# A change to a kernel

A Trainium2 kernel in raw Bass. Each change is traced through the code before it is run; then its result is given, and at the end why.

## The inputs

From the reference program:

~~~python
D_MODEL = 1024
BATCH = 1
SEQ = 256
DEPTH = 2
DEC_BATCH = 8
DEC_SEQ = 4
PAST_LEN = 2048
PAGE_SIZE = 128
D_MIX = D_MODEL
D_A = D_MIX // 4
D_B = D_MIX // 4
D_C = D_MIX // 4
D_D = D_MIX - D_A - D_B - D_C
CONV_A_W = 31
CONV_C_W = 3
CHUNK = 128
N_HEADS_B = 4
HD_B = D_B // N_HEADS_B
POOL_WINDOWS = (2, 4, 8, 16)
N_POOL_GROUPS = 4
POOL_GC = D_D // N_POOL_GROUPS
POOL_PAST = 15
D_IN = 2 * D_A + 2 * D_B + 3 * D_C + D_D
SPLIT_POINTS = (D_A, 2 * D_A, 2 * D_A + D_B, 2 * D_A + 2 * D_B, 2 * D_A + 2 * D_B + D_C,
                2 * D_A + 2 * D_B + 2 * D_C, 2 * D_A + 2 * D_B + 3 * D_C)
D_FF = (7 * D_MODEL) // 2
N_EXPERTS = 8
TOP_K = 2
MOE_BLOCK = 128
N_DENSE = (DEPTH + 1) // 2
N_MOE = DEPTH // 2
ALPHA = (2.0 * DEPTH) ** 0.25
BETA = (8.0 * DEPTH) ** -0.25
LN_EPS = 1e-5
kernel_name = "hymba_conv_gmlp_pool_deepnorm_decode"
~~~

The reference program's inputs, by name, type and shape:

~~~text
x_prompt: float32 [1, 256, 1024]
x_sample: float32 [8, 4, 1024]
state_conv_a: float32 [2, 8, 30, 256]
state_conv_c: float32 [2, 8, 2, 256]
state_pool_d: float32 [2, 8, 15, 256]
ln_in_g: float32 [1024]
ln_in_b: float32 [1024]
w_in: float32 [2, 1024, 2048]
conv_a_w: float32 [2, 31, 256]
conv_a_b: float32 [2, 256]
ln_a_g: float32 [2, 256]
ln_a_b: float32 [2, 256]
ln_v_g: float32 [2, 256]
ln_v_b: float32 [2, 256]
w_s: float32 [2, 4, 128, 128]
b_s: float32 [2, 4, 128]
conv_c_w: float32 [2, 3, 256]
w_pool: float32 [2, 4, 64, 64]
pool_scale: float32 [2, 256]
w_out: float32 [2, 1024, 1024]
ln_mix_g: float32 [2, 1024]
ln_mix_b: float32 [2, 1024]
w_ff_gate: float32 [1, 1024, 3584]
w_ff_up: float32 [1, 1024, 3584]
w_ff_down: float32 [1, 3584, 1024]
w_router: float32 [1, 1024, 8]
w_e_gate: float32 [1, 8, 1024, 3584]
w_e_up: float32 [1, 8, 1024, 3584]
w_e_down: float32 [1, 8, 3584, 1024]
ln_ffn_g: float32 [2, 1024]
ln_ffn_b: float32 [2, 1024]
~~~

## The kernel

This version passes the check below. Parts that the changes do not touch are left out, as marked.

~~~python
from contextlib import ExitStack
import numpy as np
import concourse.bass as bass
from concourse import mybir
ALU = mybir.AluOpType
ACT = mybir.ActivationFunctionType
AX_X = mybir.AxisListType.X
F32 = mybir.dt.float32
F32R = mybir.dt.float32r
I32 = mybir.dt.int32
U32 = mybir.dt.uint32
P = 128
DEPTH, D_MODEL, SEQ, DEC_BATCH, DEC_SEQ = 2, 1024, 256, 8, 4
N_SAMPLE = DEC_BATCH * DEC_SEQ
TOKENS = SEQ + N_SAMPLE
KB = D_MODEL // P
# ... lines 17 to 20 left out
D_FF, N_EXPERTS = 3584, 8
# ... lines 22 to 24 left out
TT = 3
TC = TOKENS + 2
XW = 304
TILE_ROWS = [P, P, TOKENS - 2 * P]
SLOTS = 6
SPLIT = 3
FPC = 2
CH = KB * FPC * P
GROUPS = FB // FPC
GC = 512
# ... lines 35 to 40 stand in the diff
LEVELS = (TOKENS - 1) // W
CAND = LEVELS * N_EXPERTS
N_ITEMS = N_EXPERTS + MAX_EXTRA + 1
PAIRS = N_EXPERTS // 2
# ... lines 45 to 56 left out
Z_BLOCKS = [2, 3, 0, 1, 6, 7, 4, 5, 14, 15, 12, 13, 8, 9, 10, 11]
# ... lines 58 to 68 left out
    at = 2 * KB + layer * VEC_LAYER
# ... lines 70 to 75 left out
    at = 0
# ... lines 77 to 81 left out
def build(nc, t_in, t_out):
    ctx = ExitStack()
    with ctx:
        def sb(name, shape, dt=F32):
            return ctx.enter_context(nc.sbuf_tensor(name, shape, dt))
        def sem(name):
            return ctx.enter_context(nc.semaphore(name))
# ... lines 89 to 100 left out
        ext_at = (nc.sbuf_base + 31) // 32 * 32
# ... lines 102 to 104 left out
        assert ext_at + 2 * 4 * KB * W <= nc.sbuf_base
        work_at = (nc.sbuf_base + 31) // 32 * 32
        work = sb("work", [P, FB * TOKENS])
        assert nc.sbuf_base == work_at + 4 * FB * TOKENS
# ... lines 109 to 111 left out
        odd_at = nc.sbuf_base + (P - nc.sbuf_base) % 512
        ws_t = sb("ws_t", [P, DEPTH, HEADS, CHUNK])
        ws_s = sb("ws_s", [N_SAMPLE, DEPTH, HEADS, N_SAMPLE])
# ... lines 115 to 122 stand in the diff
        w_router = sb("w_router", [P, KB, N_EXPERTS])
        rstd_at = (nc.sbuf_base + 31) // 32 * 32
        rstd_bc = sb("rstd_bc", [P, TC])
        assert nc.sbuf_base == rstd_at + 4 * TC
        scat = nc.alloc_sbuf_tensor_at("scat0", [P, TOKENS], F32R, offset=rstd_at)
        var_tok = sb("var_tok", [P, TT])
        rstd_tok = sb("rstd_tok", [P, TT])
        minus_half = sb("minus_half", [P, TT])
# ... lines 131 to 137 stand in the diff
            v = buf[:, at:at + n]
            if len(dims) == 2:
# ... lines 140 to 143 left out
        at = 0
        acc_a_w, at = part(work, at, MB, TC)
        sig_w, at = part(work, at, MB, TC)
        gv_w, at = part(work, at, MB, TC)
        gu_w, at = part(work, at, MB, TC)
        cc_w, at = part(work, at, MB, TC)
        acc_a, sig, gv, gu, cc = (v[:, :, 0:TOKENS] for v in (acc_a_w, sig_w, gv_w, gu_w, cc_w))
        vn, at = part(work, at, MB, TOKENS)
        sq_s, at = part(work, at, MB, TOKENS)
        acc_c, at = part(work, at, MB, LEN_C)
        sum_a, at = part(work, at, MB, LEN_D)
        sum_b, at = part(work, at, MB, LEN_D)
        v_tok, at = part(work, at, TT, MB * P)
# ... lines 157 to 176 left out
        at = 0
        gate_e, at = part(work, at, 2, GC)
        sel_w, _ = part(bs[:, :, :, :].rearrange("p l b t -> p (l b t)"), 0, TT, W)
        def over_work(name, shape):
# ... lines 181 to 183 left out
            assert at <= FB * TOKENS
            return t
        h_tok_hi = over_work("h_tok_hi", [P, TT, D_MODEL])
        h_tok_lo = over_work("h_tok_lo", [P, TT, D_MODEL])
        sel = over_work("sel", [P, TT, 2 * W])
        at = 0
        def slots_of(x):
            flat = x[:, :, :].rearrange("p k t -> p (k t)")
            return flat[:, 0:2 * KB * W].rearrange("p (e k n) -> p e k n", e=2, k=KB)
        xs_hi, xs_lo = slots_of(x_hi), slots_of(x_lo)
# ... lines 194 to 199 stand in the diff
        a_hi = [v[:, 0:GB * W].rearrange("p (f n) -> p f n", f=GB) for v in (ad_hi, odd_hi)]
        a_lo = [v[:, 0:GB * W].rearrange("p (f n) -> p f n", f=GB) for v in (ad_lo, odd_lo)]
# ... lines 202 to 205 left out
        slot_gate, at = part(ybuf, at, 2)
        item_pos, at = part(ybuf, at, TT, N_ITEMS)
        item_gate, at = part(ybuf, at, TT, N_ITEMS)
        logit, at = part(ybuf, at, TT, N_EXPERTS)
        logit_t, at = part(ybuf, at, TOKENS)
        key, at = part(ybuf, at, TT, N_EXPERTS)
        hot1, at = part(ybuf, at, TT, N_EXPERTS)
        hot2, at = part(ybuf, at, TT, N_EXPERTS)
        chosen, at = part(ybuf, at, TT, N_EXPERTS)
        cand_pos, at = part(ybuf, at, TT, CAND)
        cand_gate, at = part(ybuf, at, TT, CAND)
        col, at = part(ybuf, at, 8, TT)
        counts, at = part(ybuf, at, N_EXPERTS)
        is_extra, at = part(ybuf, at, CAND)
        extra_rank, at = part(ybuf, at, CAND)
        picked, at = part(ybuf, at, MAX_EXTRA, CAND)
        tmp, at = part(ybuf, at, max(MAX_EXTRA, CAND) * CAND)
        tab_f, at = part(ybuf, at, 1 + MAX_EXTRA)
        assert at <= KB * TOKENS
        def const(name, dims=None):
            a, n = cst_at(name)
            v = cst[:, a:a + n]
            return v.rearrange("p (a b) -> p a b", a=dims) if dims else v
        ident = const("ident")
        before = const("before")
# ... lines 231 to 257 left out
        logits_ready, logits_out, logits_turned = sem("logits_ready"), sem("logits_out"), sem("logits_turned")
        h_turned, h_tok_hi_done, h_tok_lo_done = sem("h_turned"), sem("h_tok_hi_done"), sem("h_tok_lo_done")
# ... lines 260 to 265 stand in the diff
        table_ready, chosen_top = sem("table_ready"), sem("chosen_top")
        chunk_done = sem("chunk_done")
# ... lines 268 to 271 left out
        sel_ready, sel_w_ready, gathered = sem("sel_ready"), sem("sel_w_ready"), sem("gathered")
        x_hi_done, x_lo_done = sem("x_hi_done"), sem("x_lo_done")
        sel_turned, scat_ready = sem("sel_turned"), sem("scat_ready")
        e_silu, e_act, a_turned = sem("e_silu"), sem("e_act"), sem("a_turned")
        a_hi_done, a_lo_done = sem("a_hi_done"), sem("a_lo_done")
        y_lo_done, y_hi_done, scattered, added = (sem("y_lo_done"), sem("y_hi_done"), sem("scattered"),
                                            sem("added"))
# ... lines 279 to 288 left out
        for layer in range(DEPTH):
            for j, c in enumerate(Z_CHUNKS):
                stream.append((t_in["w_in"][layer, 0, c], z_ready, 16 * layer + FPC * (j + 1)))
            for j, c in enumerate(OUT_CHUNKS):
                whole.append(len(stream))
                done = (w_out_done, 3 * layer + j + 1) if j < 3 else (proj_ready, KB * (proj_uses + 1))
                stream.append((t_in["w_out"][layer, c, 0], *done))
            proj_uses += 1
            if layer == 0:
# ... lines 298 to 300 left out
                for g in range(GROUPS):
                    done = (down_chunk, FPC * (g + 1)) if g < GROUPS - 1 else (proj_ready, 8 * proj_uses + 8)
# ... lines 303 to 339 left out
        def _(sp):
# ... lines 341 to 370 left out
            n_items = sp.value_load(table[0:1, 0:1], min_val=N_EXPERTS, max_val=N_EXPERTS + MAX_EXTRA)
# ... lines 372 to 376 left out
            y_out = t_out["y_t"].rearrange("(k p) t -> p k t", p=P)
            for q in range(4):
                sp.wait_ge(ln_out, OUT_AT["ffn1"] + 2 * (q + 1))
                sp.dma_start(y_out[:, 2 * q:2 * q + 2, :], h[:, 2 * q:2 * q + 2, :]).then_inc(st_y, 16)
            sp.wait_ge(st_y, 64)
        @block.tensor
        def _(pe):
# ... lines 384 to 431 left out
            def w_parts(out, c, at, hi, lo, first, last):
                slot = cut_no(c) % SPLIT
# ... lines 434 to 437 left out
            def z_first_chunk(c0, i, norm=None):
                c = c0 + i
                slot = cut_no(c) % SPLIT
# ... lines 441 to 482 left out
            def z_block(layer, n, c0):
                if layer == 0 and n == 4:
                    c = c0 + n // FPC
                    slot, at = cut_no(c) % SPLIT, Z_BLOCKS[n] % FPC * P
# ... lines 487 to 593 left out
            def dense(c0, norm):
                first = [(which, f) for which in range(2) for f in range(FPC)]
                pe.wait_ge(lo_done, cut_no(c0) + 2)
                pe.wait_ge(bias_lo, DEFERRED.index("mix0") + 1)
                for k in range(KB):
# ... lines 599 to 601 left out
                    for which, f in first:
                        last = w_parts(bank[2 * f + which][:, 0:TC], c0 + which, k * FPC * P + f * P,
                                       x_hi[:, k, 0:TC], x_lo[:, k, 0:TC], k == 0, k == KB - 1)
                        if k == KB - 1:
                            last.then_inc(up_ready if which else gate_ready, 1)
# ... lines 607 to 691 left out
            def gather_pair(p, q, first=False):
# ... lines 693 to 701 left out
                last.then_inc(gathered, 1)
# ... lines 703 to 710 left out
            def turn_pair(p, q):
                pe.wait_ge(x_rows_in, 32 * p)
# ... lines 713 to 716 left out
                last.then_inc(gathered, 1)
            def gather_one(n, half):
                pe.wait_ge(sel_ready, PAIRS + n - N_EXPERTS + 1)
# ... lines 720 to 725 left out
                last.then_inc(gathered, 1)
            def parts(out, hi, lo, w_at, columns, first, last):
                slot = (CUT0 + w_at) % SPLIT
                for n, (x, w) in enumerate(((hi, w_hi), (hi, w_lo), (lo, w_hi))):
                    ins = mm(out, x, w[slot][:, columns], start=(first and n == 0), stop=(last and n == 2),
# ... lines 731 to 736 left out
            for q in range(4):
                if q >= 2:
# ... lines 739 to 750 stand in the diff
                        pe.wait_ge(lo_done, i * CPI + CUT0 + p + 1)
                        for k in range(KB // 2):
                            kk = half * (KB // 2) + k
                            last = parts(out, xs_hi[:, e, kk, :], xs_lo[:, e, kk, :], p, slice(k * GC, (k + 1) * GC),
                                         kk == 0, kk == KB - 1)
                        last.then_inc(chunk_done, 1)
                def turn(g):
                    pe.wait_ge(e_act, i * E_GROUPS + g + 1)
                    for f in range(GB):
                        last = nc.tensor.transpose(bank[6][:, f * W:(f + 1) * W], gate_e[:, g % 2, f * P:(f + 1) * P],
                                                   ident)
                    last.then_inc(a_turned, 1)
                def down(g, half):
# ... lines 764 to 766 left out
                    for f in range(GB // 2):
                        ff = half * (GB // 2) + f
                        for d in range(2):
                            at = f * D_MODEL + d * 512
                            last = parts(bank[4 + d][:, :], a_hi[g % 2][:, ff, :], a_lo[g % 2][:, ff, :], p,
# ... lines 772 to 784 stand in the diff
                        pe.wait_ge(e_act, i * E_GROUPS + g - 1)
# ... lines 786 to 791 stand in the diff
                    if g == E_GROUPS - 1:
                        turn(g)
                    down(g - 1, 1)
                if after == "pair":
                    turn_pair(x_next, 0)
                    turn_pair(x_next, 1)
                if after == "one":
                    gather_one(i + 1, 0)
                down(E_GROUPS - 1, 0)
                if after == "pair":
                    for q in (2, 3):
# ... lines 803 to 826 stand in the diff
                    out = bank[SCATTER_BANKS[d]][:, 0:TOKENS]
                    for q in of:
                        mm(out, y_hi[q][:, d, :], scat[q][:, :], start=(q == of[0]), stop=False)
# ... lines 830 to 842 stand in the diff
        def _(act):
            A = nc.scalar.activation
# ... lines 845 to 847 left out
            def ln_squares(name, x, sq):
                for b in range(LN_BLOCKS[name]):
                    act.wait_ge(ln_xc, LN_AT[name] + b + 1)
                    A(sq[:, b, :], x[:, b, :], ACT.Square).then_inc(ln_sq, 1)
# ... lines 852 to 865 left out
            def cut(c):
# ... lines 867 to 874 left out
                A(w_hi[n % SPLIT][:, :], ring[c % SLOTS][:, :], ACT.Copy).then_inc(hi_done, 1)
            def bias_parts(bias):
                A(x_hi[:, :, TOKENS:TOKENS + 1], vec[:, bias:bias + KB].unsqueeze(2), ACT.Copy).then_inc(bias_hi, 1)
            def scaled_hi(name, x, g, first=0, last=KB):
                for b in range(first, last):
                    act.wait_ge(ln_xc, LN_AT[name] + b + 1)
                    A(x_hi[:, b, 0:TOKENS], x[:, b, :], ACT.Copy, scale=vec[:, g + b:g + b + 1]).then_inc(in_hi_done, 1)
# ... lines 882 to 886 left out
            def mixer(layer, c0):
# ... lines 888 to 935 left out
                A(v_tok[:, 0:2, :], bank[6][:, :].rearrange("p (t n) -> p t n", t=2), ACT.Copy).then_inc(v_tok_act, 1)
                act.wait_ge(v_turned, 2 * layer + 2)
                A(v_tok[0:N_SAMPLE, 2, :], bank[7][0:N_SAMPLE, 0:MB * P], ACT.Copy).then_inc(v_tok_act, 1)
# ... lines 939 to 972 left out
            def hidden_hi(f):
# ... lines 974 to 976 left out
                A(ad_hi[:, f % 2 * TOKENS:(f % 2 + 1) * TOKENS], act_d[:, f, :], ACT.Copy).then_inc(act_hi_done, 1)
# ... lines 978 to 1007 left out
            for n, (t, half) in enumerate(TURNS):
# ... lines 1009 to 1012 left out
                A(h_tok_hi[0:rows, t, half * 512:(half + 1) * 512], bank[2 + 2 * t + half][0:rows, :],
                  ACT.Copy).then_inc(h_tok_hi_done, 1)
            act.wait_ge(route, 5)
            A(col[:, 2, :], col[:, 2, :], ACT.Exp).then_inc(exp_done, 1)
            def pair_hi(p, q):
                act.wait_ge(gathered, 4 * p + q + 1)
                A(xs_hi[:, :, 2 * q:2 * q + 2, :], bank[2 + q % 2][:, :].rearrange("p (k e n) -> p e k n", k=2, e=2),
                  ACT.Copy).then_inc(x_hi_done, 1)
            def tokens_hi(n, half):
                act.wait_ge(gathered, 4 * PAIRS + 2 * (n - N_EXPERTS) + half + 1)
                A(xs_hi[:, 1, 4 * half:4 * half + 4, :], bank[2 + half][:, :].rearrange("p (k n) -> p k n", k=4),
                  ACT.Copy).then_inc(x_hi_done, 1)
            for q in range(4):
# ... lines 1026 to 1032 stand in the diff
                            act.wait_ge(chunk_done, i * CPI + SPLIT + item_place["gate", g, 1] + 1)
                            if g >= 2:
                                act.wait_ge(a_turned, i * E_GROUPS + g - 1)
                            A(gate_e[:, g % 2, :], bank[2 * (g % 2)][:, :], ACT.Silu).then_inc(e_silu, 1)
                        if kind == "parts":
                            act.wait_ge(a_turned, i * E_GROUPS + g + 1)
                            A(a_hi[g % 2], bank[6][:, :].rearrange("p (f n) -> p f n", f=GB),
                              ACT.Copy).then_inc(a_hi_done, 1)
                    if CUT_AHEAD <= p < CPI:
                        item_arrived(act, i, p)
                        act.wait_ge(chunk_done, i * CPI + p + 1)
                        A(w_hi[(CUT0 + p) % SPLIT][:, :], ring[(START + p) % SLOTS][:, :], ACT.Copy).then_inc(hi_done, 1)
                if after == "pair":
                    pair_hi(x_next, 0)
                    pair_hi(x_next, 1)
                if after == "one":
                    tokens_hi(i + 1, 0)
                def cut_next():
                    for p in range(CUT_AHEAD):
                        item_arrived(act, i + 1, p)
                        act.wait_ge(chunk_done, i * CPI + CPI + p + 1)
                        A(w_hi[(CUT0 + p) % SPLIT][:, :], ring[(START + p) % SLOTS][:, :], ACT.Copy).then_inc(hi_done, 1)
                if n_items is None:
                    cut_next()
# ... lines 1057 to 1077 stand in the diff
            with act.Fori(N_EXPERTS - 1, n_items) as i:
                item(i, 1, "one", None, n_items)
            large_ln("ffn1", r, vec_at("ln_ffn_g", 1), vec_at("ln_ffn_b", 1))
        @block.vector
        def _(dve):
# ... lines 1083 to 1094 left out
            def cut(c):
                n = cut_no(c)
                dve.wait_ge(hi_done, n + 1)
                V.tensor_tensor(w_lo[n % SPLIT][:, :], ring[c % SLOTS][:, :], w_hi[n % SPLIT][:, :].bitcast(F32),
                                ALU.subtract).then_inc(lo_done, 1)
            def bias_parts(bias):
                n = DEFERRED_BIAS.index(bias)
                dve.wait_ge(bias_hi, n + 1)
                V.tensor_tensor(x_lo[:, :, TOKENS:TOKENS + 1], vec[:, bias:bias + KB].unsqueeze(2),
                                x_hi[:, :, TOKENS:TOKENS + 1].bitcast(F32), ALU.subtract).then_inc(bias_lo, 1)
            def scaled_lo(name, x, g, b):
                dve.wait_ge(in_hi_done, in_cuts(name) + b + 1)
                V.scalar_tensor_tensor(out=x_lo[:, b, 0:TOKENS], in0=x[:, b, :], scalar=vec[:, g + b:g + b + 1],
                                       in1=x_hi[:, b, 0:TOKENS].bitcast(F32), op0=ALU.mult,
                                       op1=ALU.subtract).then_inc(in_lo_done, 1)
# ... lines 1110 to 1161 left out
            def mixer(layer, c0):
# ... lines 1163 to 1192 left out
                def sample_sums():
                    for b in range(MB):
                        dve.wait_ge(prods, MB * layer + b + 1)
                        V.tensor_reduce(sample_cols(acc_a[:, b, :]), prod_s[layer][b], AX_X, ALU.add).then_inc(summed_s, 1)
# ... lines 1197 to 1426 left out
            def step(ins):
                steps[0] += 1
                ins.then_inc(route, 1)
                dve.wait_ge(route, steps[0])
            def over_experts(v):
                return v.unsqueeze(2).broadcast_to([P, TT, N_EXPERTS])
            rank8 = const("rank8").unsqueeze(1).broadcast_to([P, TT, N_EXPERTS])
# ... lines 1434 to 1449 left out
            def top(values, hot, best):
                V.tensor_reduce(best, values, AX_X, ALU.max).then_inc(chosen_top, 1)
# ... lines 1452 to 1469 left out
            V.tensor_tensor(chosen[:, :, :], chosen[:, :, :], valid, ALU.mult).then_inc(chosen_ready, 1)
            step(V.tensor_tensor(col[:, 2, :], col[:, 1, :], col[:, 0, :], ALU.subtract))
            dve.wait_ge(pad_ready, 3)
            def tokens_low(*turns):
                for n in turns:
# ... lines 1475 to 1477 left out
                    V.tensor_tensor(h_tok_lo[0:rows, t, at], bank[2 + 2 * t + half][0:rows, :],
                                    h_tok_hi[0:rows, t, at].bitcast(F32), ALU.subtract).then_inc(h_tok_lo_done, 1)
# ... lines 1480 to 1482 left out
            item_p = item_pos[:, :, 0:N_EXPERTS]
# ... lines 1484 to 1490 left out
                        last = V.tensor_scalar(sel[0:rows, t, e * W:(e + 1) * W], const("slot")[0:rows, :],
                                               item_pos[0:rows, t, column], None, ALU.is_equal)
# ... lines 1493 to 1505 left out
            def extra_items():
# ... lines 1507 to 1538 left out
                for src, dst in ((cand_pos, item_pos), (cand_gate, item_gate)):
# ... lines 1540 to 1547 left out
                    yield
                prod = tmp[:, 0:MAX_EXTRA * CAND].rearrange("p (a b) -> p a b", a=MAX_EXTRA)
                step(V.tensor_tensor(prod, picked[:, :, :],
                                     const("cand_expert").unsqueeze(1).broadcast_to([P, MAX_EXTRA, CAND]), ALU.mult))
                yield
                step(V.tensor_reduce(tab_f[:, 1:1 + MAX_EXTRA], prod, AX_X, ALU.add))
                yield
                step(V.tensor_reduce(tab_f[:, 0:1], is_extra[:, :], AX_X, ALU.add))
                yield
# ... lines 1557 to 1562 stand in the diff
                                bank[2 + q % 2][:, :].rearrange("p (k e n) -> p e k n", k=2, e=2),
                                xs_hi[:, :, 2 * q:2 * q + 2, :].bitcast(F32), ALU.subtract).then_inc(x_lo_done, 1)
            def tokens_lo(n, half):
                dve.wait_ge(x_hi_done, 4 * PAIRS + 2 * (n - N_EXPERTS) + half + 1)
                V.tensor_tensor(xs_lo[:, 1, 4 * half:4 * half + 4, :],
                                bank[2 + half][:, :].rearrange("p (k n) -> p k n", k=4),
# ... lines 1569 to 1581 stand in the diff
                            dve.wait_ge(e_silu, i * E_GROUPS + g + 1)
# ... lines 1583 to 1589 stand in the diff
                            if g == 1 and after == "pair":
                                select(bass.ds(2 * x_next, 1), bass.ds(2 * x_next + 1, 1))
                            if g == 3 and after == "pair":
                                dve.wait_ge(row_sums, x_next)
                                V.tensor_scalar(slot_row[:, :], bank[7][:, 300:304:2], float(TOKENS), None,
                                                ALU.add).then_inc(slot_row_ready, 1)
                            if g == 3 and after == "one":
                                select(bass.ds(i + 1, 1))
                        if kind == "parts":
                            dve.wait_ge(a_hi_done, i * E_GROUPS + g + 1)
                            V.tensor_tensor(a_lo[g % 2], bank[6][:, :].rearrange("p (f n) -> p f n", f=GB),
                                            a_hi[g % 2].bitcast(F32), ALU.subtract).then_inc(a_lo_done, 1)
                    if CUT_AHEAD <= p < CPI:
                        dve.wait_ge(hi_done, i * CPI + CUT0 + p + 1)
                        V.tensor_tensor(w_lo[(CUT0 + p) % SPLIT][:, :], ring[(START + p) % SLOTS][:, :],
                                        w_hi[(CUT0 + p) % SPLIT][:, :].bitcast(F32), ALU.subtract).then_inc(lo_done, 1)
# ... lines 1606 to 1609 left out
                if after == "one":
                    tokens_lo(i + 1, 0)
                def cut_next():
                    for p in range(CUT_AHEAD):
                        dve.wait_ge(hi_done, i * CPI + CPI + CUT0 + p + 1)
                        V.tensor_tensor(w_lo[(CUT0 + p) % SPLIT][:, :], ring[(START + p) % SLOTS][:, :],
                                        w_hi[(CUT0 + p) % SPLIT][:, :].bitcast(F32), ALU.subtract).then_inc(lo_done, 1)
                if n_items is None:
                    cut_next()
# ... lines 1619 to 1624 stand in the diff
                                           in0=bank[4 + half][:, :].rearrange("p (k n) -> p k n", k=4),
# ... lines 1626 to 1634 stand in the diff
                    return
                dve.wait_ge(r_start, KB)
                for d in range(KB):
                    dve.wait_ge(scattered, n_scat * KB + d + 1)
                    V.tensor_tensor(r[:, d, :], r[:, d, :], bank[SCATTER_BANKS[d]][:, 0:TOKENS],
                                    ALU.add).then_inc(added, 1)
                if after == "one":
# ... lines 1642 to 1659 stand in the diff
        @block.gpsimd
        def _(pool):
            G = nc.gpsimd
            def layer_norm_root(name):
                n = LNS.index(name)
                pool.wait_ge(ln_ve, n + 1)
                G.tensor_tensor(rstd_tok[:, :], var_tok[:, :], minus_half[:, :], ALU.pow).then_inc(ln_rs, 1)
            G.memset(w_pool[:, :, :, :], 0.0).then_inc(pool_set, 1)
            pool.wait_ge(pool_set, 1)
            def load_past(layer):
                for ext, past, src, done in ((ext_a, PAST_A, "past_a", past_a), (ext_c, PAST_C, "past_c", past_c),
                                             (ext_d, POOL_PAST, "past_d", past_d)):
                    for b in range(MB):
                        v = samples_of(ext, b, past, 0, past)
                        s = t_in[src][layer, b * P:(b + 1) * P]
                        for half in range(2):
                            lo = 4 * half
                            G.dma_start(v[:, lo:lo + 4, :], s[:, lo:lo + 4, :]).then_inc(done, 16)
# ... lines 1678 to 1697 left out
            def store_rows(layer, ext, past, name, done):
                for b in range(MB):
                    G.dma_start(t_out[name + "_p"][layer, b * P:(b + 1) * P], ext[:, b, SEQ:SEQ + past]).then_inc(done, 16)
                    G.dma_start(t_out[name + "_s"][layer, b * P:(b + 1) * P],
                                samples_of(ext, b, past, DEC_SEQ, DEC_SEQ + past)).then_inc(done, 16)
            for layer in range(DEPTH):
# ... lines 1704 to 1711 left out
                for b in range(MB):
                    G.dma_start(t_out["v_p"][layer, b * P:(b + 1) * P], vn[:, b, SEQ - CHUNK:SEQ]).then_inc(st_v, 16)
                    G.dma_start(t_out["v_s"][layer, b * P:(b + 1) * P], vn[:, b, SEQ:TOKENS]).then_inc(st_v, 16)
# ... lines 1715 to 1718 left out
                layer_norm_root(f"mix{layer}")
# ... lines 1720 to 1724 left out
                if layer + 1 == DEPTH:
                    pool.wait_ge(st_v, 64 * DEPTH)
# ... lines 1727 to 1742 stand in the diff
PARAMS = 3 * DEPTH + 1
_OUTS = {"y_t": (D_MODEL, TOKENS), "conv_a_p": (DEPTH, MB * P, PAST_A), "conv_a_s": (DEPTH, MB * P, DEC_BATCH, PAST_A),
# ... lines 1745 to 1753 left out
def constants():
# ... lines 1755 to 1760 left out
    c["slot"] = np.tile(np.arange(W), (P, 1))
    c["rank8"] = np.tile(N_EXPERTS - np.arange(N_EXPERTS), (P, 1))
# ... lines 1763 to 1769 left out
def kernel(**inputs):
# ... lines 1771 to 1774 left out
    rows = np.concatenate([x["x_prompt"].reshape(SEQ, D_MODEL), x["x_sample"].reshape(N_SAMPLE, D_MODEL)])
# ... lines 1776 to 1797 left out
    t_out = {k: nc.dram_tensor(f"out_{k}", s, F32, kind="ExternalOutput").ap() for k, s in _OUTS.items()}
# ... lines 1799 to 1811 left out
~~~

## The check

Each version is built for the chip and then run in the instruction-level simulator with its race detector on. The run must end, and the outputs must be finite and agree with the reference within bounds. A version can fail by a data race, a semaphore race, a deadlock, NaN or inf, wrong values, a read of memory that it has not written, or a refusal by the build. The simulator fills memory that was never written with NaN and refuses most reads of bytes that still belong to an earlier tile.

## Change 1, to the kernel above

~~~diff
--- before.py
+++ after.py
@@ -35,6 +35,7 @@
 E_GROUPS = D_FF // GC
 GB = GC // P
 CPI = 6 * E_GROUPS
+TABLED = N_EXPERTS - 2
 assert CPI % SLOTS == 0 and CPI % SPLIT == 0
 W = 128
 MAX_EXTRA = 2 * TOKENS // (W + 1)
@@ -115,8 +116,9 @@
         assert odd_at + 2 * 4 * GB * W <= nc.sbuf_base
         num_at = (nc.sbuf_base + 4 * TT * W + 31) // 32 * 32
         bs = sb("bs", [P, DEPTH, MB, TOKENS])
-        assert num_at + 8 * TT <= nc.sbuf_base
+        assert num_at + 32 + 8 * TT <= nc.sbuf_base
         row_num = nc.alloc_sbuf_tensor_at("row_num", [P, TT, 2], F32R, offset=num_at)
+        token_row = nc.alloc_sbuf_tensor_at("token_row", [P, 2, TT], U32, offset=num_at + 32)
         pool_at = (nc.sbuf_base + 31) // 32 * 32
         w_pool = sb("w_pool", [P, DEPTH, MB, P])
         assert pool_at + 128 + 4 * TOKENS <= nc.sbuf_base
@@ -131,7 +133,7 @@
         table = sb("table", [1, 1 + MAX_EXTRA], I32)
         slot_row = sb("slot_row", [P, 2], U32)
         x_rows = nc.alloc_sbuf_tensor_at("x_rows", [P, 2, D_MODEL], F32, offset=h_at)
-        token_rows = nc.dram_tensor("token_rows", [TT * P, D_MODEL], F32, kind="Internal").ap()
+        token_rows = nc.dram_tensor("token_rows", [TT * P + TABLED * W, D_MODEL], F32, kind="Internal").ap()
         bank = [ctx.enter_context(nc.psum_tensor(f"bank{i}", [P, 512], F32)) for i in range(8)]
         def part(buf, at, *dims):
             n = int(np.prod(dims))
@@ -194,6 +196,8 @@
         y_hi = [nc.alloc_sbuf_tensor_at(f"y_hi{e}", [P, KB, W], F32R, offset=o) for e, o in enumerate((ext_at, h_at))]
         y_lo = [nc.alloc_sbuf_tensor_at(f"y_lo{e}", [P, KB, W], F32R, offset=o + 4 * KB * W)
                 for e, o in enumerate((ext_at, h_at))]
+        y_rows = [nc.alloc_sbuf_tensor_at(f"y_rows{e}", [P, D_MODEL], F32, offset=ext_at + 4 * D_MODEL * e) for e in range(2)]
+        mix_rows = [[x_rows[:, 0, :], x_rows[:, 1, :]], [y_rows[0][:, :], y_rows[1][:, :]], [x_rows[:, 0, :], x_rows[:, 1, :]]]
         scat = [scat, nc.alloc_sbuf_tensor_at("scat1", [P, TOKENS], F32R, offset=-(-pool_at // 128) * 128)]
         odd_hi = nc.alloc_sbuf_tensor_at("odd_hi", [P, GB * W], F32R, offset=odd_at)
         odd_lo = nc.alloc_sbuf_tensor_at("odd_lo", [P, GB * W], F32R, offset=odd_at + 4 * GB * W)
@@ -260,6 +264,10 @@
         pad_ready, r_start = sem("pad_ready"), sem("r_start")
         rows_staged, rows_out, row_sums = sem("rows_staged"), sem("rows_out"), sem("row_sums")
         row_num_set = sem("row_num_set")
+        y_out, y_rows_out, token_row_ready = sem("y_out"), sem("y_rows_out"), sem("token_row_ready")
+        y_rows_free = sem("y_rows_free")
+        mix_rows_in = [sem(f"mix_rows_in{t}") for t in range(TT)]
+        rows_mixed, mix_turned, mix_added = sem("rows_mixed"), sem("mix_turned"), sem("mix_added")
         slot_row_ready, x_rows_in = sem("slot_row_ready"), sem("x_rows_in")
         route, exp_done, chosen_ready, pos_ready = (sem("route"), sem("exp_done"),
                                                     sem("chosen_ready"), sem("pos_ready"))
@@ -739,12 +747,28 @@
                     pe.wait_ge(x_lo_done, q - 1)
                 gather_pair(0, q, True)
             pe.sem_inc(chunk_done, SPLIT)
-            pe.sem_inc(added, (PAIRS + 1) * KB)
-            pe.sem_inc(scattered, PAIRS * KB)
-            def item(i, e, x_from, n_scat, after, x_next=None, begun=False):
-                def hidden(kind, g, halves=(0, 1), i=i, e=e, x_from=x_from):
+            pe.sem_inc(added, N_EXPERTS * KB)
+            pe.sem_inc(scattered, (N_EXPERTS - 1) * KB)
+            for s in (sel_w_ready, sel_turned, scat_ready):
+                pe.sem_inc(s, TABLED)
+            for s in (y_hi_done, y_lo_done):
+                pe.sem_inc(s, 2 * TABLED)
+            def turn_mix(n):
+                t, half = n // 2, n % 2
+                rows = TILE_ROWS[t]
+                pe.wait_ge(rows_mixed, t + 1)
+                if n:
+                    pe.wait_ge(mix_added, n)
+                for k in range(4):
+                    kk = 4 * half + k
+                    last = nc.tensor.transpose(bank[7][:, k * P:k * P + rows], mix_rows[t][0][0:rows, kk * P:(kk + 1) * P],
+                                               ident[0:rows, 0:rows])
+                last.then_inc(mix_turned, 1)
+            def item(i, e, x_from, after, x_next=None, tabled=False):
+                n_scat = i if after == "one" else N_EXPERTS - 1
+                def hidden(kind, g):
                     out = bank[2 * (g % 2) + (kind == "up")][:, 0:GC]
-                    for half in halves:
+                    for half in range(2):
                         p = item_place[kind, g, half]
                         if kind == "gate" and g == 0:
                             pe.wait_ge(x_lo_done, x_from + (half + 1 if after == "one" else 2 * half + 2))
@@ -772,13 +796,15 @@
                                          slice(at, at + 512), g == 0 and ff == 0,
                                          g == E_GROUPS - 1 and ff == GB - 1)
                     last.then_inc(chunk_done, 1)
-                hidden("gate", 0, (1,) if begun else (0, 1))
-                pe.wait_ge(sel_w_ready, i + 1)
-                pe.wait_ge(added, (n_scat + 1) * KB)
-                for t in range(TT):
-                    rows = TILE_ROWS[t]
-                    last = nc.tensor.transpose(bank[7][:, t * P:t * P + rows], sel_w[0:rows, t, :], ident[0:rows, 0:rows])
-                last.then_inc(sel_turned, 1)
+                hidden("gate", 0)
+                if not tabled:
+                    pe.wait_ge(sel_w_ready, i + 1)
+                    pe.wait_ge(added, (n_scat + 1) * KB)
+                    for t in range(TT):
+                        rows = TILE_ROWS[t]
+                        last = nc.tensor.transpose(bank[7][:, t * P:t * P + rows], sel_w[0:rows, t, :],
+                                                   ident[0:rows, 0:rows])
+                    last.then_inc(sel_turned, 1)
                 hidden("up", 0)
                 for g in range(1, E_GROUPS):
                     if g >= 2:
@@ -786,6 +812,8 @@
                     hidden("gate", g)
                     if g == 3 and after == "pair":
                         number_rows(x_next)
+                    if after == "hold" and not tabled:
+                        turn_mix(g - 1)
                     turn(g - 1)
                     hidden("up", g)
                     down(g - 1, 0)
@@ -803,24 +831,18 @@
                         pe.wait_ge(x_lo_done, 4 * x_next + q - 1)
                         turn_pair(x_next, q)
                 down(E_GROUPS - 1, 1)
-                if after == "pair":
-                    hidden("gate", 0, (0,), i + 1, 0, 4 * x_next)
                 if after == "one":
                     gather_one(i + 1, 1)
-                if after == "hold":
+                if after != "one":
                     return
                 pe.wait_ge(scat_ready, i + 1)
                 of = (0, 1)
                 for d in range(KB):
                     if d % 4 == 0:
                         pe.wait_ge(y_lo_done, i * 2 + d // 4 + 1)
-                    if d == 5 and after == "pair":
-                        pe.wait_ge(x_lo_done, 4 * x_next + 3)
-                    if d == 6 and after == "pair":
-                        pe.wait_ge(x_lo_done, 4 * x_next + 4)
-                    if d == 5 and after == "one":
+                    if d == 5:
                         pe.wait_ge(x_lo_done, 4 * PAIRS + 2 * (i + 1 - N_EXPERTS) + 1)
-                    if d == 6 and after == "one":
+                    if d == 6:
                         pe.wait_ge(x_lo_done, 4 * PAIRS + 2 * (i + 1 - N_EXPERTS) + 2)
                     if d == 7:
                         pe.wait_ge(added, (n_scat + 1) * KB + 1)
@@ -830,13 +852,13 @@
                         last = mm(out, y_lo[q][:, d, :], scat[q][:, :], start=False, stop=(q == of[-1]))
                     last.then_inc(scattered, 1)
             for j in range(PAIRS - 1):
-                item(2 * j, 0, 4 * j, j + PAIRS, "hold", begun=j > 0)
-                item(2 * j + 1, 1, 4 * j, j + PAIRS, "pair", j + 1)
-            item(N_EXPERTS - 2, 0, 4 * (PAIRS - 1), N_EXPERTS - 1, "hold", begun=True)
+                item(2 * j, 0, 4 * j, "hold", tabled=True)
+                item(2 * j + 1, 1, 4 * j, "pair", j + 1, tabled=True)
+            item(N_EXPERTS - 2, 0, 4 * (PAIRS - 1), "hold")
             pe.wait_ge(table_ready, 1)
             n_items = pe.value_load(table[0:1, 0:1], min_val=N_EXPERTS, max_val=N_EXPERTS + MAX_EXTRA)
             with pe.Fori(N_EXPERTS - 1, n_items) as i:
-                item(i, 1, 2 * i, i, "one")
+                item(i, 1, 2 * i, "one")
             for _ in ln_sums("ffn1", r, sq_l, lambda b: pe.wait_ge(added, n_items * KB + b + 1)):
                 pass
         @block.scalar
@@ -1026,7 +1048,7 @@
                 pair_hi(0, q)
             for s in (st_a, st_c, st_d):
                 act.wait_ge(s, 64 * DEPTH)
-            def item(i, e, after, x_next=None, n_items=None):
+            def item(i, e, after, x_next=None, n_items=None, tabled=False):
                 for p in range(CPI + 1):
                     for kind, g in before_split(p):
                         if kind == "silu":
@@ -1057,21 +1079,28 @@
                 else:
                     with act.If(i < n_items - 1):
                         cut_next()
+                if after == "pair":
+                    pair_hi(x_next, 2)
+                    pair_hi(x_next, 3)
                 act.wait_ge(chunk_done, i * CPI + SPLIT + CPI)
+                if tabled:
+                    act.wait_ge(y_rows_free, i + 1)
+                    for half in range(2):
+                        A(y_rows[e][:, 512 * half:512 * half + 512], bank[4 + half][:, :], ACT.Copy).then_inc(y_out, 1)
+                    return
                 act.wait_ge(scat_ready, i + 1)
                 if e:
                     act.wait_ge(r_start, KB)
+                else:
+                    act.wait_ge(mix_turned, 4)
                 for half in range(2):
                     A(y_hi[e][:, 4 * half:4 * half + 4, :], bank[4 + half][:, :].rearrange("p (k n) -> p k n", k=4),
                       ACT.Copy, scale=slot_gate[:, e:e + 1]).then_inc(y_hi_done, 1)
-                if after == "pair":
-                    pair_hi(x_next, 2)
-                    pair_hi(x_next, 3)
                 if after == "one":
                     tokens_hi(i + 1, 1)
             with act.Fori(0, PAIRS - 1) as j:
-                item(2 * j, 0, "hold")
-                item(2 * j + 1, 1, "pair", j + 1)
+                item(2 * j, 0, "hold", tabled=True)
+                item(2 * j + 1, 1, "pair", j + 1, tabled=True)
             item(N_EXPERTS - 2, 0, "hold")
             act.wait_ge(table_ready, 1)
             n_items = act.value_load(table[0:1, 0:1], min_val=N_EXPERTS, max_val=N_EXPERTS + MAX_EXTRA)
@@ -1557,6 +1586,27 @@
                 step(V.tensor_scalar(tab_f[:, 0:1], tab_f[:, 0:1], float(N_EXPERTS), None, ALU.add))
                 yield
                 V.tensor_copy(table[0:1, :], tab_f[0:1, :]).then_inc(table_ready, 1)
+                yield
+                step(V.tensor_scalar(key[:, :, :], rank8, float(N_EXPERTS - TABLED), None, ALU.is_gt))
+                yield
+                step(V.scalar_tensor_tensor(out=logit[:, :, :], in0=item_p, scalar=float(W), in1=key[:, :, :],
+                                            op0=ALU.is_lt, op1=ALU.mult))
+                yield
+                step(V.tensor_scalar(key[:, :, :], rank8, -float(W), float(TT * P + W * N_EXPERTS - TOKENS),
+                                     ALU.mult, ALU.add))
+                yield
+                step(V.tensor_tensor(key[:, :, :], key[:, :, :], item_p, ALU.add))
+                yield
+                step(V.tensor_tensor(key[:, :, :], key[:, :, :], logit[:, :, :], ALU.mult))
+                yield
+                for which, at in ((hot1, 6), (chosen, 7)):
+                    step(V.tensor_tensor(logit[:, :, :], key[:, :, :], which[:, :, :], ALU.mult))
+                    yield
+                    step(V.tensor_reduce(col[:, at, :], logit[:, :, :], AX_X, ALU.add))
+                    yield
+                step(V.tensor_tensor(col[:, 7, :], col[:, 7, :], col[:, 6, :], ALU.subtract))
+                yield
+                V.tensor_scalar(token_row[:, :, :], col[:, 6:8, :], float(TOKENS), None, ALU.add).then_inc(token_row_ready, 1)
             def pair_lo(p, q):
                 dve.wait_ge(x_hi_done, 4 * p + q + 1)
                 V.tensor_tensor(xs_lo[:, :, 2 * q:2 * q + 2, :],
@@ -1569,13 +1619,29 @@
                                 xs_hi[:, 1, 4 * half:4 * half + 4, :].bitcast(F32), ALU.subtract).then_inc(x_lo_done, 1)
             for q in range(4):
                 pair_lo(0, q)
-            def item(i, e, n_scat, after, x_next=None, n_items=None, beside=iter(())):
-                for t in range(TT):
-                    rows = TILE_ROWS[t]
-                    last = V.tensor_scalar(sel_w[0:rows, t, :], const("slot")[0:rows, :],
-                                           item_pos[0:rows, t, bass.ds(i, 1)], item_gate[0:rows, t, bass.ds(i, 1)],
-                                           ALU.is_equal, ALU.mult)
-                last.then_inc(sel_w_ready, 1)
+            def mix(t):
+                rows = TILE_ROWS[t]
+                first, second = mix_rows[t]
+                dve.wait_ge(mix_rows_in[t], 32)
+                V.tensor_scalar(first[0:rows, :], first[0:rows, :], col[0:rows, 4, t:t + 1], None, ALU.mult)
+                V.scalar_tensor_tensor(out=first[0:rows, :], in0=second[0:rows, :], scalar=col[0:rows, 5, t:t + 1],
+                                       in1=first[0:rows, :], op0=ALU.mult, op1=ALU.add).then_inc(rows_mixed, 1)
+            def add_mix(n):
+                t, half = n // 2, n % 2
+                rows = TILE_ROWS[t]
+                dve.wait_ge(mix_turned, n + 1)
+                part_r = r[:, 4 * half:4 * half + 4, t * P:t * P + rows]
+                V.tensor_tensor(part_r, part_r, bank[7][:, :].rearrange("p (k n) -> p k n", k=4)[:, :, 0:rows],
+                                ALU.add).then_inc(mix_added, 1)
+            def item(i, e, after, x_next=None, n_items=None, beside=iter(()), tabled=False):
+                n_scat = i if after == "one" else N_EXPERTS - 1
+                if not tabled:
+                    for t in range(TT):
+                        rows = TILE_ROWS[t]
+                        last = V.tensor_scalar(sel_w[0:rows, t, :], const("slot")[0:rows, :],
+                                               item_pos[0:rows, t, bass.ds(i, 1)], item_gate[0:rows, t, bass.ds(i, 1)],
+                                               ALU.is_equal, ALU.mult)
+                    last.then_inc(sel_w_ready, 1)
                 for p in range(CPI + 1):
                     for kind, g in before_split(p):
                         if kind == "act":
@@ -1583,7 +1649,12 @@
                             dve.wait_ge(chunk_done, i * CPI + SPLIT + item_place["up", g, 1] + 1)
                             V.tensor_tensor(gate_e[:, g % 2, :], gate_e[:, g % 2, :], bank[2 * (g % 2) + 1][:, :],
                                             ALU.mult).then_inc(e_act, 1)
-                            if g == 0:
+                            if after == "hold" and not tabled:
+                                if g:
+                                    add_mix(g - 1)
+                                if g in (0, 2, 4):
+                                    mix(g // 2)
+                            if g == 0 and not tabled:
                                 dve.wait_ge(sel_turned, i + 1)
                                 V.tensor_scalar(scat[e][:, :], bank[7][:, 0:TOKENS], 0.0, None, ALU.is_gt)
                                 V.tensor_reduce(slot_gate[:, e:e + 1], bank[7][:, 0:TOKENS], AX_X, ALU.max).then_inc(scat_ready, 1)
@@ -1619,6 +1690,11 @@
                 else:
                     with dve.If(i < n_items - 1):
                         cut_next()
+                if after == "pair":
+                    pair_lo(x_next, 2)
+                    pair_lo(x_next, 3)
+                if tabled:
+                    return
                 for half in range(2):
                     dve.wait_ge(y_hi_done, i * 2 + half + 1)
                     V.scalar_tensor_tensor(out=y_lo[e][:, 4 * half:4 * half + 4, :],
@@ -1626,9 +1702,6 @@
                                            scalar=slot_gate[:, e:e + 1],
                                            in1=y_hi[e][:, 4 * half:4 * half + 4, :].bitcast(F32), op0=ALU.mult,
                                            op1=ALU.subtract).then_inc(y_lo_done, 1)
-                if after == "pair":
-                    pair_lo(x_next, 2)
-                    pair_lo(x_next, 3)
                 if after == "one":
                     tokens_lo(i + 1, 1)
                 if after == "hold":
@@ -1642,18 +1715,18 @@
                     V.memset(scat[0][:, :].bitcast(F32), 0.0)
             V.tensor_copy(row_num[:, :, :], const("row_no").unsqueeze(2).broadcast_to([P, TT, 2])).then_inc(row_num_set, 1)
             beside = extra_items()
-            item(0, 0, PAIRS, "hold", beside=beside)
-            item(1, 1, PAIRS, "pair", 1, beside=beside)
+            item(0, 0, "hold", beside=beside, tabled=True)
+            item(1, 1, "pair", 1, beside=beside, tabled=True)
             for _ in beside:
                 pass
             with dve.Fori(1, PAIRS - 1) as j:
-                item(2 * j, 0, j + PAIRS, "hold")
-                item(2 * j + 1, 1, j + PAIRS, "pair", j + 1)
-            item(N_EXPERTS - 2, 0, N_EXPERTS - 1, "hold")
+                item(2 * j, 0, "hold", tabled=True)
+                item(2 * j + 1, 1, "pair", j + 1, tabled=True)
+            item(N_EXPERTS - 2, 0, "hold")
             dve.wait_ge(table_ready, 1)
             n_items = dve.value_load(table[0:1, 0:1], min_val=N_EXPERTS, max_val=N_EXPERTS + MAX_EXTRA)
             with dve.Fori(N_EXPERTS - 1, n_items) as i:
-                item(i, 1, i, "one", None, n_items)
+                item(i, 1, "one", None, n_items)
             ln_centre("ffn1", r)
             ln_variance("ffn1")
             ln_scale("ffn1", r)
@@ -1727,16 +1800,34 @@
                     pool.wait_ge(ln_xn, OUT_AT["mix1"] + KB)
                     for v in (h_tok_hi, h_tok_lo, sel):
                         G.memset(v[:, 2, :].bitcast(F32), 0.0).then_inc(pad_ready, 1)
+                    pool.sem_inc(y_rows_free, 2)
                     for t in range(TT):
                         pool.wait_ge(rows_staged, t + 1)
                         G.dma_start(token_rows[t * P:(t + 1) * P, :], x_rows[:, t % 2, :]).then_inc(rows_out, 16)
                     pool.wait_ge(rows_out, 16 * TT)
-                    for pair in range(1, PAIRS):
-                        pool.wait_ge(slot_row_ready, pair)
-                        for e in range(2):
-                            G.indirect_dma_start(
-                                out=x_rows[:, e, :], out_offset=None, in_=token_rows[:, :],
-                                in_offset=bass.IndirectOffsetOnAxis(slot_row[:, e:e + 1], 0)).then_inc(x_rows_in, 16)
+                    def fetch(out, at, done, n=TT * P):
+                        G.indirect_dma_start(out=out, out_offset=None, in_=token_rows[0:n, :],
+                                             in_offset=bass.IndirectOffsetOnAxis(at, 0)).then_inc(done, 16)
+                    for i in range(TABLED):
+                        if i % 2:
+                            pair = i // 2 + 1
+                            pool.wait_ge(slot_row_ready, pair)
+                            for e in range(2):
+                                fetch(x_rows[:, e, :], slot_row[:, e:e + 1], x_rows_in)
+                        pool.wait_ge(y_out, 2 * (i + 1))
+                        at = TT * P + i * W
+                        G.dma_start(token_rows[at:at + W, :], y_rows[i % 2][:, :]).then_inc(y_rows_out, 16)
+                        pool.wait_ge(y_rows_out, 16 * (i + 1))
+                        pool.sem_inc(y_rows_free, 1)
+                    pool.wait_ge(token_row_ready, 1)
+                    pool.wait_ge(gathered, 4 * PAIRS)
+                    for t in range(TT):
+                        if t == 2:
+                            pool.wait_ge(mix_turned, 2)
+                        rows = TILE_ROWS[t]
+                        for c in range(2):
+                            fetch(mix_rows[t][c][0:rows, :], token_row[0:rows, c, t:t + 1], mix_rows_in[t],
+                                  TT * P + TABLED * W)
                 layer_norm_root(f"ffn{layer}")
             for s in (st_a, st_c, st_d, st_v):
                 pool.wait_ge(s, 64 * DEPTH)
~~~

### Trace

1. Hunks in order.
- `TABLED` = 6; `token_row` sits beside `row_num`; `token_rows` grows to 384 + 768 rows.
- `y_rows` alias `ext_at`; `mix_rows` reuse `x_rows` and `y_rows`. New semaphores.
- PE: initial increments change, `turn_mix` writes bank 7, tabled items skip the `sel_w` transposes, scatter only in "one" items.
- ACT: tabled items copy banks 4 and 5 to `y_rows`; item 6 waits `mix_turned` 4.
- DVE: `token_row` arithmetic on `key`, `logit`, `col`; `mix`, `add_mix`; tabled items return early.
- Pool: stores `y_rows`, fetches pairs, then gathers `mix_rows`.

2. Space. `token_row` is 2*3*4 = 24 bytes at `num_at + 32`; `row_num` takes 24 bytes from `num_at`, so they are disjoint. The assert asks for `num_at + 56`. `num_at` skips 4*TT*W for `sel_w`, which occupies the front of `bs`. `y_rows` 0 and 1 cover 8192 bytes from `ext_at`, inside the asserted 2*4*8*128 = 8192.

3. Preset counts, item 6 (i=6). `sel_w_ready`, `sel_turned`, `scat_ready` start at 6 and the waits ask 7. `y_hi_done` starts at 12 and the wait asks 13. `added` starts at 64; with `n_scat` = 7 PE asks (7+1)*8 = 64. `scattered` starts at 56 and DVE asks 57 on. Item 7 raises `added` to 72, and `ln_sums` asks 8*8+b+1 = 65..72. The numbers fit.

4. Could Pool and ACT lock? `y_rows_free` starts at 2. Item 0 asks 1, item 1 asks 2, item 2 asks 3, which Pool gives after storing item 0. For i=1 Pool waits `slot_row_ready` 1, set at g == 3 of item 1, and issues the two fetches before it asks `y_out` 4; PE's `pe.wait_ge(x_rows_in, 32 * p)` is therefore fed before item 1 ends. No cycle appears.

5. Are the table rows right? For e < 6, `key` becomes -128*(8-e) + 384 + 1024 - 288 + pos; adding `TOKENS` gives 384 + 128e + pos, matching `at = TT * P + i * W`. A masked entry gives row 288, the padding row, as `slot_row` uses `TOKENS`. `col` has 8 columns, so 6 and 7 exist. Each of these instructions goes through `step`, which waits `route`. Where columns 4 and 5 are filled is left out.

6. Does each gather land before use and after the old readers? `mix_rows[0]` is `x_rows`; `gathered` 16 shows the last pair was turned. `mix_rows[1]` is `y_rows`; all six `y_rows_out` are waited. `mix_rows[2]` waits `mix_turned` 2, after turns 0 and 1, and those follow mix(0). Each pair of gathers has its own semaphore and full count 32. ACT overwrites `y_rows` as `y_hi[0]` only after `mix_turned` 4. This closes.

7. `mix(t)` on DVE. The first instruction is `V.tensor_scalar(first[0:rows, :], first[0:rows, :], ...)` with no increment. The next takes `in1=first[0:rows, :]` and writes `first`, with no wait between. Is queue order enough? The Trainium skill's VectorE page says the DRAIN does not make a same-engine read-after-write safe: the tail of a tile just written was read stale without a semaphore. The same file wraps dependent DVE pairs in `step` for that purpose. Here 1024 columns are written and read back at once, for t = 0, 1 and 2. No line orders the two accesses. That is an unordered access to the same SBUF bytes.

8. Bank 7 in item 6. PE transposes `sel_w` into bank 7 and raises `sel_turned` to 7. DVE at g = 0, in program order: `e_act`, then `mix(0)` raising `rows_mixed` to 1, then `dve.wait_ge(sel_turned, i + 1)`, then the `scat` read of `bank[7][:, 0:TOKENS]` and the `slot_gate` reduce.
PE at g = 1: `hidden("gate", 1)`, then `turn_mix(0)`, which waits `rows_mixed` 1; n is 0, so `mix_added` is not waited. It then transposes into bank 7 columns 0 to 511.
`rows_mixed` 1 comes before the two bank 7 reads, so it does not cover them.

9. Does another PE wait cover them? `pe.wait_ge(e_act, i * E_GROUPS + g - 1)` is guarded by g >= 2. `turn(0)` and `hidden("up", 1)` stand after `turn_mix(0)`. `hidden("gate", 1)` waits `lo_done` for its own chunks. The exact place table is left out. With gate0, up0, gate1 at places 0 to 5, splitting place p needs chunk p - 3 finished, so the splits of places 4 and 5 need only chunks 1 and 2, while DVE's act for g = 0 needs `up` 0's second half, place 3. Those `lo_done` values can come before the act. No printed wait on `scat_ready` stands in front of `turn_mix(0)` either. PE writes bank 7 while DVE reads it, in every quadrant, and `scat` or `slot_gate` for expert 6 can take mixed rows.

10. Later turns. `turn_mix(n)` for n = 1..5 waits `mix_added` n, so `add_mix(n-1)` has read bank 7. After `add_mix(5)`, item 7's `sel_w` writes come later on DVE and PE waits `sel_w_ready` 8. Only n = 0 is open.

11. Could item 6 deadlock? At g = 0 DVE waits `mix_rows_in[0]` 32, which needs `y_out` 12 from item 5 and `token_row_ready`, finished during `beside`. Pool reaches it. For t = 2 Pool waits `mix_turned` 2, given at g = 2, and DVE's `mix(2)` is at g = 4. It goes through.

12. Forecast. Counts, addresses and liveness hold up. Two unordered pairs stand: the DVE write and read of `first` inside `mix`, present on every schedule and met first at item 6, g = 0; and PE's `turn_mix(0)` against DVE's bank 7 reads just after. Both are data races that the detector should report before values are compared.

Verdict before the run: it fails with a data race (chance of passing: 6 in 100).

### Result

The version failed with a data race.

~~~text
RaceCondition: Single-core race (core 0)
READ(x_rows_52) without proper synchronization with prior op WRITE(x_rows_52) which is DVE instruction #1107, but this READ is only synchronized with DVE instructions through #1103.
Prior Instruction I-13542 : DVE TensorScalarPtr wait:S[mix_rows_in0]>=32 out=[dt.float32@x_rows_52_set:[[2048, 128], [1, 1024]]] in=[dt.float32@x_rows_52_set:[[2048, 128], [1, 1024]], dt.float32@ybuf_set+596:[[2304, 128], [1, 1]]] op0=AluOpType.mult reverse0=False op1=AluOpType.bypass reverse1=False apply_transpose=False is_tensor_scalar_addr=False is_scalar_tensor_tensor=False is_tensor_tensor_scan=False negate_second_output=False 
Current Instruction I-13543 : DVE TensorScalarPtr out=[dt.float32@x_rows_52_set:[[2048, 128], [1, 1024]]] in=[dt.float32@x_rows_52_set+1024:[[2048, 128], [1, 1024]], dt.float32@ybuf_set+599:[[2304, 128], [1, 1]], dt.float32@x_rows_52_set:[[2048, 128], [1, 1024]]] op0=AluOpType.mult reverse0=False op1=AluOpType.add reverse1=False apply_transpose=False is_tensor_scalar_addr=False is_scalar_tensor_tensor=True is_tensor_tensor_scan=False negate_second_output=False  update:S[rows_mixed]++1
~~~

## Trying a fix

Step 7 found it: the message's WRITE is DVE #1107 (I-13542), `mix`'s multiply; the READ is I-13543's `in1`, synchronized only through #1103. `step` supplies the missing wait. Step 9's `turn_mix(0)` needs `scat_ready` 7; `add_mix` likewise lacks the printed `r_start` wait.

~~~diff
--- before.py
+++ after.py
@@ -760,4 +760,6 @@
                 if n:
                     pe.wait_ge(mix_added, n)
+                else:
+                    pe.wait_ge(scat_ready, TABLED + 1)
                 for k in range(4):
                     kk = 4 * half + k
@@ -1624,5 +1626,5 @@
                 first, second = mix_rows[t]
                 dve.wait_ge(mix_rows_in[t], 32)
-                V.tensor_scalar(first[0:rows, :], first[0:rows, :], col[0:rows, 4, t:t + 1], None, ALU.mult)
+                step(V.tensor_scalar(first[0:rows, :], first[0:rows, :], col[0:rows, 4, t:t + 1], None, ALU.mult))
                 V.scalar_tensor_tensor(out=first[0:rows, :], in0=second[0:rows, :], scalar=col[0:rows, 5, t:t + 1],
                                        in1=first[0:rows, :], op0=ALU.mult, op1=ALU.add).then_inc(rows_mixed, 1)
@@ -1630,4 +1632,5 @@
                 t, half = n // 2, n % 2
                 rows = TILE_ROWS[t]
+                dve.wait_ge(r_start, KB)
                 dve.wait_ge(mix_turned, n + 1)
                 part_r = r[:, 4 * half:4 * half + 4, t * P:t * P + rows]
~~~

Each multiply now completes before its row is read, and `scat_ready` reaches 7 only after both bank 7 reads. DVE gives that count without needing `turn_mix(0)`, so no cycle forms; `step` runs three more times, outside the hardware loops. The `r_start` wait should be met well before item 6. The main risk is a later fault in left-out lines, such as the filling of gate columns 4 and 5, or wrong values. Chance of passing: 80 in 100.

The patched version passed the check.

The run confirms that the patched version passes; it was not run on a chip. `step` cures the reported pair, and `scat_ready` 7 follows both bank 7 reads. The `r_start` wait rests on left-out lines: which engine raises `r_start`, and whether `mix_turned` already implies it, is not printed, so it may be more order than needed. No hunk was tested alone. `turn_mix(0)` can no longer overlap those reads.

## Why change 1 failed

The deciding rule comes from the Trainium skill's VectorE page: the DRAIN does not make a same-engine read-after-write safe, and a semaphore does. Nothing protected this pair before the change, which added both instructions.

Chip harm is unclear. The page measured a stale `[P,1]` scalar operand and a stale tail read at once. Here both instructions walk the 1024 columns, so the tail is read late, which is neither of those two cases.

The trace in hindsight. Step 7 decided it and names the reported pair. Step 5 is false in "Each of these instructions goes through `step`": the last one, writing `token_row`, carries `.then_inc(token_row_ready, 1)` instead, and Pool waits for that.

Step 9 rests on left-out lines, as do steps 10 and 12 where they call that pair open. It assumes the place table, and `before_split`, which sets where DVE's g = 0 block falls among its splits, is not printed. If that block precedes the split of place 5, `lo_done` covers the bank 7 reads. The runs do not settle this second race; the patched version closes it with the wait for `scat_ready`.

To carry over. When a change adds two VectorE instructions in a row where the second reads what the first wrote, look for an increment on the first and a wait on it before the second. When a semaphore is meant to release a PSUM bank to another engine, check that its increment is carried by the last read of that bank, or by a later compute instruction or drain of the reading engine.
